# A change to a kernel

A Trainium2 kernel in Tile for eight cores. Each change is traced through the code before it is run; then its result is given, and at the end why.

## The inputs

From the reference program:

~~~python
D_MODEL = 1024
BATCH = 1
SEQ = 256
DEPTH = 2
HEAD_DIM = 64
N_HEADS_A = 4
N_HEADS_B = 6
N_HEADS_C = 6
WIDTH_A = N_HEADS_A * HEAD_DIM
WIDTH_B = N_HEADS_B * HEAD_DIM
WIDTH_C = N_HEADS_C * HEAD_DIM
MIX_WIDTH = WIDTH_A + WIDTH_B + WIDTH_C
DIFF_DIM = HEAD_DIM // 2
ROPE_THETA = 500000.0
ROPE_FRACTION = 4
Q_BLOCK = 128
DILATED_CONFIGS = ((128, 1), (512, 4), (2048, 16))
SW_BLOCK = 64
GRID_W = 64
NA_ROWS_MAX = 8
NA_COLS = 16
D_FF_DENSE = 2816
N_EXPERTS = 8
TOP_K = 2
D_FF_EXPERT = 3584
N_DENSE = (DEPTH + 1) // 2
N_MOE = DEPTH // 2
DEEPNORM_ALPHA = (2 * DEPTH) ** 0.25
DEEPNORM_BETA = (8 * DEPTH) ** -0.25
LN_EPS = 1e-5
NEG = -1e30
kernel_name = 'hybrid_diff_dilated_natten_moe_encoder'
_drawn_inputs = setup_float32
def setup_float32(seed: int = 0) -> dict:
    key = jax.random.key(0)
    ks = jax.random.split(key, 18)
    D = D_MODEL
    f32 = jnp.float32
    def nrm(k, shape, scale):
        return jax.random.normal(k, shape, f32) * scale
    col_scale = np.ones(3 * MIX_WIDTH, np.float32)
    off = 0
    for w in (WIDTH_A, WIDTH_B, WIDTH_C):
        col_scale[off + 2 * w: off + 3 * w] = DEEPNORM_BETA
        off += 3 * w
    return {
        'x': nrm(ks[0], (BATCH, SEQ, D), 1.0),
        'w_in': nrm(ks[1], (DEPTH, D, 3 * MIX_WIDTH), D ** -0.5) * jnp.asarray(col_scale),
        'w_out': nrm(ks[2], (DEPTH, MIX_WIDTH, D), MIX_WIDTH ** -0.5 * DEEPNORM_BETA),
        'beta_mix': 1.0 + nrm(ks[3], (DEPTH, MIX_WIDTH), 0.02),
        'diff_lambda': nrm(ks[4], (DEPTH, 4, DIFF_DIM), 0.1),
        'diff_norm_g': 1.0 + nrm(ks[5], (DEPTH, HEAD_DIM), 0.02),
        'na_rpb': nrm(ks[6], (DEPTH, N_HEADS_C, 2 * NA_ROWS_MAX - 1, 2 * NA_COLS - 1), 0.02),
        'ln1_g': 1.0 + nrm(ks[7], (DEPTH, D), 0.02),
        'ln1_b': nrm(ks[8], (DEPTH, D), 0.02),
        'ln2_g': 1.0 + nrm(ks[9], (DEPTH, D), 0.02),
        'ln2_b': nrm(ks[10], (DEPTH, D), 0.02),
        'ffn_w_gate': nrm(ks[11], (N_DENSE, D, D_FF_DENSE), D ** -0.5),
        'ffn_w_up': nrm(ks[12], (N_DENSE, D, D_FF_DENSE), D ** -0.5),
        'ffn_w_down': nrm(ks[13], (N_DENSE, D_FF_DENSE, D), D_FF_DENSE ** -0.5 * DEEPNORM_BETA),
        'moe_w_router': nrm(ks[14], (N_MOE, D, N_EXPERTS), D ** -0.5),
        'moe_w_gate': nrm(ks[15], (N_MOE, N_EXPERTS, D, D_FF_EXPERT), D ** -0.5),
        'moe_w_up': nrm(ks[16], (N_MOE, N_EXPERTS, D, D_FF_EXPERT), D ** -0.5),
        'moe_w_down': nrm(ks[17], (N_MOE, N_EXPERTS, D_FF_EXPERT, D), D_FF_EXPERT ** -0.5 * DEEPNORM_BETA),
    }
def setup_float32(seed=0):
    import zlib
    import numpy as np
    out = dict(_drawn_inputs(seed))
    spreads = {}
    factors = {'beta_mix': 7.239, 'diff_lambda': 3.895, 'diff_norm_g': 8.0, 'na_rpb': 64.0}
    for name, (base, spread) in spreads.items():
        noise = np.random.default_rng([zlib.crc32(name.encode()), seed]).standard_normal(out[name].shape)
        drawn = base * np.exp(spread * noise) if base else spread * noise
        out[name] = __import__('jax').numpy.asarray(drawn.astype(out[name].dtype))
    for name, factor in factors.items():
        out[name] = (out[name] * factor).astype(out[name].dtype)
    return out
def setup_inputs():
    return {k: jnp.asarray(v).astype(jnp.bfloat16) for k, v in setup_float32(0).items()}
~~~

## The kernel

This version passes the check below. Parts that the changes do not touch are left out, as marked.

~~~python
import math
import numpy as np
import ml_dtypes
import concourse.bass as bass
from concourse import mybir
BF = mybir.dt.bfloat16
F32 = mybir.dt.float32
I32 = mybir.dt.int32
ALU = mybir.AluOpType
AF = mybir.ActivationFunctionType
AX = mybir.AxisListType
ALL = [list(range(8))]
NEG = -1e30
ALPHA = 4 ** 0.25
EPS = 1e-5
GUW = 10752
NMIN = 48
S8 = ("core_a", "core_b", "hbm")
def input_shard_spec():
    return {
        "w_out": (None, S8, None),
        "beta_mix": (None, S8),
        "ffn_w_gate": (None, None, S8),
        "ffn_w_up": (None, None, S8),
        "ffn_w_down": (None, S8, None),
        "moe_w_gate": (None, None, None, S8),
        "moe_w_up": (None, None, None, S8),
        "moe_w_down": (None, None, S8, None),
    }
def _bf(a):
    return np.ascontiguousarray(np.asarray(a, np.float32).astype(ml_dtypes.bfloat16))
def _kind(core):
    return "A" if core < 2 else ("B" if core < 5 else "C")
def _log_table():
    logs = np.log(np.array([1.0, 2.0, 3.0]))
    best = None
    for c in np.linspace(-2, 2, 8001):
        v = (logs + c).astype(np.float32)
        q = v.astype(ml_dtypes.bfloat16).astype(np.float32)
        d = q - v
        err = d.max() - d.min()
        if best is None or err < best[0]:
            best = (err, q)
    return best[1]
def _tables():
# ... lines 46 to 51 left out
    for core in range(8):
# ... lines 53 to 68 left out
        p = np.arange(128)
        isa = 1.0 if kd == "A" else 0.0
        flags[core, :, 0] = isa
        flags[core, :, 1] = EPS if kd == "A" else 1.0
        flags[core, :, 8] = isa / 64.0
        flags[core, :, 12] = EPS * 256
        flags[core, :, 7] = -0.5
        flags[core, :, 2] = 1.0 if kd == "C" else 0.0
        sc = 32 ** -0.5 if kd == "A" else 0.125
        for h in range(2):
            inh = (p // 64) == h
            if kd == "A":
                flags[core, :, 3 + 2 * h] = sc * (inh & ((p % 64) < 32))
                flags[core, :, 4 + 2 * h] = sc * (inh & ((p % 64) >= 32))
            else:
                flags[core, :, 3 + 2 * h] = sc * inh
        t = np.arange(256)
# ... lines 86 to 89 left out
        elif kd == "C":
            cq, ck = (t % 64)[:, None], (t % 64)[None, :]
            st = np.clip(cq - 8, 0, 48)
            full = np.where((ck >= st) & (ck < st + 16), 0.0, NEG)
        else:
            full = np.zeros((256, 256))
        for c in range(2):
            bias[core, :, c] = full[c * 128:(c + 1) * 128][::-1]
    def bits(a):
        return np.ascontiguousarray(a.reshape(8, 128, -1).astype(np.float32)).view(np.uint16)
    tab = np.concatenate([_bf(perm).view(np.uint16), _bf(bias).reshape(8, 128, 512).view(np.uint16), bits(flags), bits(rope)], 2)
    return np.ascontiguousarray(tab).view(np.float32)
def kernel(tc, ins, outs):
    nc = tc.nc
    out = outs[0]
    V, A, G, T = nc.vector, nc.scalar, nc.gpsimd, nc.tensor
# ... lines 106 to 123 left out
    with contextlib.ExitStack() as es:
# ... lines 125 to 127 left out
        mg = es.enter_context(tc.sbuf_pool(name="moeg", bufs=6))
        pm = es.enter_context(tc.psum_pool(name="pm", bufs=4))
        pbs = contextlib.ExitStack()
        pb = pbs.enter_context(tc.psum_pool(name="pbig", bufs=4))
        early = contextlib.ExitStack()
        sp = early.enter_context(tc.sbuf_pool(name="work", bufs=1))
        def after(dma, marker):
            if marker is not None:
                tc.add_manual_dep(dma.ins, marker.ins.name, mybir.DependencyInfo(
                    mybir.DependencyClass.Sync, mybir.DependencyReason.DATA), reason="prefetch")
        def order(ins, prev):
            tc.add_manual_dep(ins.ins, prev.ins.name, mybir.DependencyInfo(
                mybir.DependencyClass.NoSync, mybir.DependencyReason.SCHED_ONLY), reason="order")
        def bcast(outt, int_, **kw):
            with tc.collective(replica_groups=ALL, shared_outs=[outt], sems=1) as cc:
                (recv,) = cc.sems
                inc = cc.remote_dma_broadcast_einops(outt, int_, remote_sem=recv, **kw)
                cc.wait_inc(recv, inc, acquire=[outt])
        SPD = nc.sync.dma_start
# ... lines 147 to 152 left out
        E = [mg.tile([128, GUW], BF, name=f"E{i}", tag="mg") for i in range(2)]
# ... lines 154 to 156 left out
        wdF = E[1][:, 3072:6144].rearrange("p (k f) -> p k f", k=3)
        wo = [E[0][:, 8704:9728], E[1][:, 6144:7168]]
        def load_win(l, j):
            return SPD(wins[l][:, j], ins["w_in"][l].rearrange("(k p) f -> p k f", p=128)[:, :, bass.ds(qoff + j * st, 128)])
        x = ins["x"]
        pidV = nc.vector.partition_id()
        AD = nc.scalar.dma_start
        tiny = cp.tile([128, 1], F32, name="tiny")
        V.memset(tiny[:], 0.0)
        def table(fn, marker=None):
            t_ = sm.tile([128, 1], F32, name="tt")
            a_ = A.activation(t_[:], tiny[:], fn)
            after(a_, marker)
            return a_
        tb0 = table(AF.Exp)
        cb = cp.tile([128, 320], BF, name="cb")
        ident, jrev = cb[:, 0:128], cb[:, 128:256]
        selt = cb[:, 256:320].rearrange("p (c m) -> p c m", c=2)
        xtok = sp.tile([128, 2, 1024], BF, name="xtok", tag="rcv")
        SPD(xtok[:, 0, :], x[0, 0:128, :])
        SPD(cb[:], d_cb[:, :])
        SPD(xtok[:, 1, :], x[0, 128:256, :])
        load_win(0, 1)
        load_win(0, 0)
        tabf = sp.tile([128, 848], F32, name="tab")
        SPD(tabf[:], d_tab[bass.ds(pid, 1), :, :].rearrange("o p f -> (o p) f"))
        tab = tabf[:].bitcast(BF)
        perm = tab[:, 0:128]
        cbias = tab[:, 128:640].rearrange("p (c k) -> p c k", c=2)
        flg = tabf[:, 320:336]
        rope = tabf[:, 336:848].rearrange("p (a f) -> p a f", a=2)
        rt = ins["na_rpb"]
        rpb = [sp.tile([128, 2, 2, 256], BF, name=f"rg{l}") for l in range(2)]
        pidA = nc.scalar.partition_id()
        cheadA = (pidA - 5) * ((pidA + 3) // 8) * 2
        def load_rpb(l, hs, dma=SPD, ch=chead, cs=(0, 1), bs=(0, 1)):
            for h in hs:
                for c in cs:
                    for b in bs:
                        src = bass.AP(rt[0].tensor, (ch + h) * 465 + l * 6 * 465 + (6 - 2 * c + b) * 31 - 48, [[1, 64], [31, 4], [1, 64]])
                        d_ = dma(rpb[l][64 * b:64 * b + 64, h, c, :].rearrange("p (r k) -> p r k", r=4), src)
                        if dma is AD:
                            after(d_, tb0)
            return d_
        load_rpb(0, (0,), AD, cheadA)
        load_win(0, 2)
        load_rpb(0, (1,))
        dl = cp.tile([128, 2, 128], BF, name="dl")
        AD(dl[:], ins["diff_lambda"].rearrange("l a d -> l (a d)").partition_broadcast(128))
        bet = cp.tile([128, 2], BF, name="bet")
        AD(bet[:], ins["beta_mix"].rearrange("l p -> p l"))
        gn = cp.tile([128, 2], BF, name="gn")
        for h in range(2):
            AD(gn[64 * h:64 * h + 64, :], ins["diff_norm_g"].rearrange("l p -> p l"))
        SPD(wo[0], ins["w_out"][0])
        SPD(wgF, ins["ffn_w_gate"][0].rearrange("(k p) f -> p k f", p=128))
        xres_b = sp.tile([128, 256], BF, name="xres_b")
        for q in range(4):
            SPD(xres_b[32 * q:32 * q + 32, :], x[0, bass.ds(pid * 32, 32), 256 * q:256 * q + 256])
        SPD(wuF, ins["ffn_w_up"][0].rearrange("(k p) f -> p k f", p=128))
        selqt = cp.tile([4, 128], BF, name="selqt")
        SPD(selqt[:], d_selq[:, :])
        lnp = sp.tile([4, 4, 2, 256], BF, name="lnp", tag="xa")
        for i, nm in enumerate(("ln1_g", "ln1_b", "ln2_g", "ln2_b")):
            SPD(lnp[:, i], ins[nm].rearrange("l (q f) -> q l f", q=4))
        cf = cp.tile([128, 776], F32, name="cf")
        SPD(cf[:], d_cf[:, :])
        identf, onesb, iota, onesf = cf[:, 0:128], cf[:, 128:256], cf[:, 256:768], cf[:, 768:776]
        SPD(wdF[:, 0:2, :], ins["ffn_w_down"][0, 0:256, :].rearrange("(k p) f -> p k f", p=128))
        SPD(wdF[0:96, 2, :], ins["ffn_w_down"][0, 256:352, :])
        pending = []
        def q_(cost, fn):
            pending.append((cost, fn))
        def issue(budget, marker):
            while pending and pending[0][0] <= budget:
                cost, fn = pending.pop(0)
                budget -= cost
                after(fn(), marker)
        def issue_upto(n, marker):
            while pending and not (len(wgus) == n and pending[0][0] == 1.39 and len(pending) % 6 == 0):
                cost, fn = pending.pop(0)
                after(fn(), marker)
        wr = cp.tile([128, 8, 8], BF, name="wr")
        mb = cp.tile([128, 512], BF, name="mb")
        g2b = cp.tile([128, 2, 128], BF, name="g2b")
        upper, ones_b = mb[:, 0:128], mb[:, 128:256]
        aI = mb[:, 256:512].rearrange("p (i m) -> p i m", i=2)
        wdp = mw.tile([128, 4, 1024], BF, name="wdp")
        wgus = []
        def ld_gu(e, nm, o, h):
            if o == 0 and h == 0:
                w = mg.tile([128, GUW], BF, name="wgu", tag="mg")
                wgus.append(w)
            ks = slice(4 * h, 4 * h + 4)
            wv = wgus[e][:, 0:7680].rearrange("p (k f) -> p k f", k=8)
            d_ = SPD(wv[:, ks, o:o + 448], ins[nm][0, e].rearrange("(k p) f -> p k f", p=128)[:, ks])
            if o and h:
                merges.append((e, lambda wv=wv: G.tensor_copy(wv[:, :, 448:512], wv[:, :, 896:960])))
            return d_
        def ld_dn(e, a, n):
            return SPD(wgus[e][:, 7680:10752].rearrange("p (k f) -> p k f", k=3)[:, a:a + n], ins["moe_w_down"][0, e, a * 128:(a + n) * 128, :].rearrange("(k p) f -> p k f", p=128))
        merges = []
        def merge_upto(e, marker):
            while merges and merges[0][0] <= e:
                m_i = merges.pop(0)[1]()
                after(m_i, marker)
                if "xg" in marks and e > 2:
                    order(m_i, marks["xg"])
        for j in (1, 0, 2):
            q_(1.46, lambda j=j: load_win(1, j))
        q_(0.8, lambda: SPD(wo[1], ins["w_out"][1]))
        for e in range(8):
            for nm, o in (("moe_w_gate", 0), ("moe_w_up", 512)):
                for h in range(2):
                    q_(1.39, lambda e=e, nm=nm, o=o, h=h: ld_gu(e, nm, o, h))
                    if e == 0 and o == 0:
                        for c in range(2):
                            for b in range(2):
                                q_(0.2, lambda h=h, c=c, b=b: load_rpb(1, (h,), cs=(c,), bs=(b,)))
            q_(1.6, lambda e=e: ld_dn(e, 0, 2))
            q_(0.8, lambda e=e: ld_dn(e, 2, 1))
            if e == 2:
                for t in range(2):
                    q_(1.6, lambda t=t: SPD(wdp[64 * t:64 * t + 64], ins["moe_w_down"][0].rearrange("(j two) r d -> two r j d", two=2)[t, 384:448]))
                q_(0.45, lambda: SPD(wr[:], ins["moe_w_router"][0].rearrange("(k p) e -> p k e", p=128)))
                q_(0.36, lambda: SPD(mb[:], d_mb[:, :]))
                for i_, nm in enumerate(("ln2_g", "ln2_b")):
                    q_(0.2, lambda i_=i_, nm=nm: SPD(g2b[:, i_, :], ins[nm][1:2, bass.ds(pid * 128, 128)].rearrange("o d -> (o d)").partition_broadcast(128)))
        zero = cp.tile([128, 128], BF, name="zero")
        zmov = cp.tile([128, 512], BF, name="zmov")
        V.memset(zero[:], 0.0)
        V.memset(zmov[:], 0.0)
        marks = {}
        def warm(n, marker):
            pool_, tg_ = (pm, "m") if marks.get("pb_closed") else (pb, "big")
            wt_ = pool_.tile([128, 512], F32, name="warm", tag=tg_)
            for _ in range(n):
                after(T.matmul(wt_[:], zero[:], zmov[:], start=True, stop=True), marker)
        issue(5.3, None)
        warm(6, None)
        xT = sp.tile([128, 8, 256], BF, name="xT", tag="xc")
        for half in range(2):
            tp = pm.tile([128, 4, 256], BF, name="tp0", tag="m")
            for c in range(2):
                for k in range(4):
                    T.transpose(tp[:, k, c * 128:(c + 1) * 128], xtok[:, c, (half * 4 + k) * 128:(half * 4 + k + 1) * 128], ident)
            mk = V.tensor_copy(xT[:, half * 4:half * 4 + 4, :], tp[:])
            warm(1 + 2 * half, mk)
        nlam, fvec = [], []
        def make_lam(l):
            li = 0.8 - 0.6 * math.exp(-0.3 * l)
            pr = sm.tile([128, 2, 32], F32, name="pr")
            d4 = dl[:, l, :].rearrange("p (a b d) -> p a b d", a=2, b=2)
            V.tensor_tensor(pr[:], d4[:, :, 0, :], d4[:, :, 1, :], op=ALU.mult)
            ss = sm.tile([128, 2], F32, name="ss")
            V.tensor_reduce(ss[:], pr[:], axis=AX.X, op=ALU.add)
            ee = sm.tile([128, 2], F32, name="ee")
            A.activation(ee[:], ss[:], AF.Exp)
            df = sm.tile([128, 1], F32, name="df")
            V.scalar_tensor_tensor(df[:], ee[:, 1:2], -li, ee[:, 0:1], op0=ALU.add, op1=ALU.subtract)
            nl = cp.tile([128, 1], F32, name=f"nlam{l}")
            V.tensor_tensor(nl[:], df[:], flg[:, 0:1], op=ALU.mult)
            nlam.append(nl)
        def finish_lam(l, mk):
            li = 0.8 - 0.6 * math.exp(-0.3 * l)
            t0 = sm.tile([128, 1], F32, name="t0")
            after(V.tensor_scalar(t0[:], gn[:, l:l + 1], 1.0 - li, -1.0, op0=ALU.mult, op1=ALU.add), mk)
            V.tensor_scalar(t0[:], t0[:], flg[:, 0:1], 1.0, op0=ALU.mult, op1=ALU.add)
            fv = cp.tile([128, 1], F32, name=f"fv{l}")
            V.tensor_tensor(fv[:], t0[:], bet[:, l:l + 1], op=ALU.mult)
            fvec.append(fv)
        vx = [sp.tile([128, 2, 2, 65], BF, name=f"vx{i}") for i in range(1)]
        V.memset(vx[0][:, :, :, 64:65], 1.0)
        lnb = sp.tile([128, 4, 2, 256], BF, name="lnb")
        def make_lnb(mk, a):
            for i in range(a, a + 2):
                ps = pm.tile([128, 512], F32, name="ps", tag="m")
                after(T.matmul(ps[:], selqt[:], lnp[:, i].rearrange("p a f -> p (a f)"), start=True, stop=True), mk)
                A.copy(lnb[:, i].rearrange("p a f -> p (a f)"), ps[:])
        mhalf = cp.tile([128, 1], F32, name="mhalf")
        V.memset(mhalf[:], -0.5)
        make_lam(0)
        make_lam(1)
        jrevC = sp.tile([128, 128], BF, name="jrevC")
        V.tensor_scalar(jrevC[:], jrev, flg[:, 2:3], None, op0=ALU.mult)
        def attention(l, mov, stat):
            w = wins[l]
            w_out = wo[l]
            qkr = []
            qk = [pm.tile([128, 256], F32, name="qk%d" % i, tag="m") for i in (1, 0)]
            for half in ((0, 4), (4, 8)) if l else ((0, 8),):
                for i in (1, 0):
                    for k in range(*half):
                        mk = T.matmul(qk[1 - i][:], w[:, i, k, :], mov(k), start=(k == 0), stop=(k == 7))
                        if i == 1 and k == 0:
                            first = mk
            v_ps = pm.tile([128, 2, 128], F32, name="v_ps", tag="m")
            for j, i in enumerate((1, 0)):
                bf = sp.tile([128, 256], BF, name="qkb%d" % i, tag="qkb%d" % i)
                A.copy(bf[:], qk[j][:])
                t1 = sp.tile([128, 256], F32, name="t1", tag="t1%d" % i)
                V.tensor_tensor(t1[:], qk[j][:], rope[:, 0, :], op=ALU.mult)
                rp = pm.tile([128, 256], F32, name="rp", tag="m")
                T.matmul(rp[:], perm, bf[:], start=True, stop=True)
                t2 = sp.tile([128, 256], F32, name="t2", tag="t2%d" % i)
                V.tensor_tensor(t2[:], rp[:], rope[:, 1, :], op=ALU.mult)
                r = sp.tile([128, 256], BF, name="qkr%d" % i, tag="qkr%d" % i)
                V.tensor_tensor(r[:], t1[:], t2[:], op=ALU.add)
                qkr.append(r)
            kr, qr = qkr
            for c in range(2):
                for k in range(8):
                    T.matmul(v_ps[:, c, :], stat(k, c), w[:, 2, k, :], start=(k == 0), stop=(k == 7))
            v_sb = vx[0]
            qm = sp.tile([128, 2, 2, 256], BF, name="qm", tag="qm")
            for m in range(2):
                V.tensor_scalar(qm[:, 0, m, :], qr[:], flg[:, 3 + m:4 + m], None, op0=ALU.mult)
            for m in range(2):
                qm_i = A.activation(qm[:, 1, m, :], qr[:], AF.Copy, scale=flg[:, 5 + m:6 + m])
            A.copy(v_sb[:, :, :, 0:64], v_ps[:].rearrange("p c (h d) -> p c h d", h=2))
            if l == 0:
                finish_lam(0, qm_i)
                finish_lam(1, qm_i)
            p_sb = [sp.tile([128, 2, 2, 256], BF, name="p_sb%d" % h, tag="p_sb%d" % h) for h in range(2)]
            nmx = [[sm.tile([128, 2], F32, name="nmx%d%d" % (h, m)) for m in range(2)] for h in range(2)]
            small = lambda nm: [sm.tile([128, 2], F32, name=nm + str(h)) for h in range(2)]
            s1, an, rs, s0c, ssq, bas, fac = (small(nm) for nm in ("s1", "an", "rs", "s0c", "ssq", "bas", "fac"))
            pT = sp.tile([128, 2, 2, 2, 256], BF, name="pT", tag="pT")
            osq = [sp.tile([128, 64], F32, name="osq%d" % c, tag="osq%d" % c) for c in range(2)]
            o0 = [sp.tile([128, 2, 64], F32, name="o0%d" % h, tag="t1%d" % h) for h in range(2)]
            ow = [sp.tile([128, 2, 64], F32, name="ow%d" % h, tag="t2%d" % h) for h in range(2)]
            on = sp.tile([128, 2, 2, 64], BF, name="on", tag="on")
            ms_ = tc.manual_schedule(engines={mybir.EngineType.DVE, mybir.EngineType.Activation})
            ms_.__enter__()
            pts = {}
            def score(h, m):
                s_ps = pb.tile([128, 2, 256], F32, name="s_ps", tag="big")
                for c in range(2):
                    T.matmul(s_ps[:, c, :], jrev, cbias[:, c, :], start=True, stop=False)
                    T.matmul(s_ps[:, c, :], jrevC[:], rpb[l][:, h, c, :], start=False, stop=False)
                    marks["s"] = T.matmul(s_ps[:, c, :], qm[:, h, m, c * 128:(c + 1) * 128], kr[:], start=False, stop=True)
                V.tensor_reduce(nmx[h][m][:], s_ps[:], axis=AX.X, op=ALU.max, negate=True)
                for c in range(2):
                    A.activation(p_sb[h][:, m, c, :], s_ps[:, c, :], AF.Exp, bias=nmx[h][m][:, c:c + 1])
            def flip(h, m):
                pts[h, m] = pm.tile([128, 2, 256], BF, name="pt_ps", tag="m")
                for c in range(2):
                    for kc in range(2):
                        T.transpose(pts[h, m][:, kc, c * 128:(c + 1) * 128], p_sb[h][:, m, c, kc * 128:(kc + 1) * 128], ident)
                V.tensor_copy(pT[:, h, m], pts[h, m][:])
            o_l = {}
            def weigh(h, m):
                o_l[h, m] = pb.tile([128, 2, 65], F32, name="o_ps", tag="big")
                for c in range(2):
                    for kc in range(2):
                        mko = T.matmul(o_l[h, m][:, c, :], pT[:, h, m, kc, c * 128:(c + 1) * 128], v_sb[:, kc, h, :], start=(kc == 0), stop=(kc == 1))
                return mko
            def first_map(h):
                V.tensor_scalar(an[h][:], o_l[h, 0][:, :, 64], nlam[l][:], None, op0=ALU.mult)
                V.tensor_copy(s1[h][:], o_l[h, 0][:, :, 64])
                V.scalar_tensor_tensor(s0c[h][:], s1[h][:], flg[:, 1:2], s1[h][:], op0=ALU.mult, op1=ALU.mult)
                V.tensor_copy(o0[h][:], o_l[h, 0][:, :, 0:64])
            def mix(h):
                V.reciprocal(rs[h][:], o_l[h, 1][:, :, 64])
                V.tensor_tensor(an[h][:], an[h][:], rs[h][:], op=ALU.mult)
                for c in range(2):
                    V.scalar_tensor_tensor(ow[h][:, c, :], o_l[h, 1][:, c, 0:64], an[h][:, c:c + 1], o0[h][:, c, :], op0=ALU.mult, op1=ALU.add)
            def norm(h):
                for c in range(2):
                    V.scalar_tensor_tensor(osq[c][:], ow[h][:, c, :], 1.0, ow[h][:, c, :], op0=ALU.mult, op1=ALU.mult, accum_out=ssq[h][:, c:c + 1])
                V.scalar_tensor_tensor(bas[h][:], ssq[h][:], flg[:, 8:9], s0c[h][:], op0=ALU.mult, op1=ALU.add)
                G.tensor_tensor(fac[h][:], bas[h][:], mhalf[:].to_broadcast([128, 2]), op=ALU.pow)
            def scale_o(h):
                V.tensor_tensor(on[:, :, h, :], ow[h][:], fac[h][:].rearrange("p (c o) -> p c o", o=1).to_broadcast([128, 2, 64]), op=ALU.mult)
            score(0, 0)
            score(0, 1)
            score(1, 0)
            flip(0, 0)
            score(1, 1)
            warm(2, marks["s"])
            weigh(0, 0)
            flip(0, 1)
            mk = weigh(0, 1)
            warm(2, mk)
            first_map(0)
            flip(1, 0)
            mk = weigh(1, 0)
            warm(2, mk)
            mix(0)
            flip(1, 1)
            mk1 = weigh(1, 1)
            norm(0)
            first_map(1)
            mix(1)
            norm(1)
            scale_o(0)
            warm(10 if l else 8, mk1)
            scale_o(1)
            ot_ps = pm.tile([128, 256], BF, name="ot_ps", tag="m")
            for c in range(2):
                T.transpose(ot_ps[:, c * 128:(c + 1) * 128], on[:, c].rearrange("p h d -> p (h d)"), ident)
            oT = sp.tile([128, 256], BF, name="oT", tag="oT")
            V.tensor_scalar(oT[:], ot_ps[:], fvec[l][:], None, op0=ALU.mult)
            ms_.__exit__(None, None, None)
            return first, lambda c, hf, ps: T.matmul(ps, oT[:, c::2], w_out[:, hf * 512:(hf + 1) * 512], start=True, stop=True)
        def rs_ln(proj, xres, gi, nm, npre, pool=None):
            src = sp.tile([128, 2, 1024], BF, name="src", tag="src")
            for hf in range(2):
                for c in range(2):
                    ps = pm.tile([128, 512], F32, name="part", tag="m")
                    pj_i = proj(c, hf, ps[:])
                    mk = (V.tensor_copy if c == 0 else A.copy)(src[:, c, hf * 512:(hf + 1) * 512], ps[:])
            issue(npre, mk)
            if nm != "b":
                warm(3, pj_i)
            if nm == "c":
                router_bias(mk)
            if nm == "b":
                warm(5, mk)
            if nm == "a":
                make_lnb(mk, 0)
                warm(3, mk)
            rcv = sp.tile([128, 2, 1024], BF, name="rcv" + nm, tag="rcv")
            with tc.collective(replica_groups=ALL, shared_outs=[rcv[:]], sems=2) as cc:
                incs = [cc.remote_dma_broadcast_einops(rcv[:, :, 512 * i:512 * i + 512], src[:, :, 512 * i:512 * i + 512], remote_sem=cc.sems[i], rearrange="R (S t) c f -> S (R t) c f") for i in range(2)]
                for i in range(2):
                    cc.wait_inc(cc.sems[i], incs[i], acquire=[rcv[:, :, 512 * i:512 * i + 512]])
            stp = pm.tile([128, 2], F32, name="stp", tag="m")
            T.matmul(stp[:], onesb, flg[:, 11:13], start=True, stop=False)
            y = pm.tile([128, 256], F32, name="y", tag="m")
            for q in range(4):
                for c in range(2):
                    mky = T.matmul(y[32 * q:32 * q + 32, :], selt[:, c, :], rcv[:, c, 256 * q:256 * q + 256], start=(c == 0), stop=(c == 1))
            marks["src"] = mk
            warm(2 if nm == "b" else 3, mky)
            z = sp.tile([128, 256], F32, name="z", tag="z")
            st2 = sm.tile([128, 2], F32, name="st2")
            V.scalar_tensor_tensor(z[:], xres[:], ALPHA, y[:], op0=ALU.mult, op1=ALU.add, accum_out=st2[:, 0:1])
            junk = sp.tile([128, 256], F32, name="junk", tag="zg")
            A.activation(junk[:], z[:], AF.Square, accum_out=st2[:, 1:2])
            if nm == "c":
                raw_logits(z)
            T.matmul(stp[:], onesb, st2[:], start=False, stop=True)
            var = sm.tile([128, 1], F32, name="var")
            mean = sm.tile([128, 2], F32, name="mean")
            mk = V.tensor_copy(mean[:], stp[:])
            if nm == "a":
                make_lnb(mk, 2)
            if nm != "c":
                warm(3, mk)
            V.scalar_tensor_tensor(var[:], mean[:, 0:1], mean[:, 0:1], mean[:, 1:2], op0=ALU.mult, op1=ALU.subtract, reverse1=True)
            rstd = sm.tile([128, 1], F32, name="rstd" + nm)
            G.tensor_tensor(rstd[:], var[:], mhalf[:], op=ALU.pow)
            g_, b_ = lnb[:, 2 * (gi % 2), gi // 2, :], lnb[:, 2 * (gi % 2) + 1, gi // 2, :]
            zg = sp.tile([128, 256], F32, name="zg", tag="zg")
            V.scalar_tensor_tensor(zg[:], z[:], mean[:, 0:1], g_, op0=ALU.subtract, op1=ALU.mult)
            xb = (pool or sp).tile([128, 256], BF, name="xb", tag="xb")
            def make_xb(mk):
                after(V.scalar_tensor_tensor(xb[:], zg[:], rstd[:], b_, op0=ALU.mult, op1=ALU.add), mk)
            if nm == "c":
                return xb, mean, rstd, make_xb
            make_xb(None)
            def residual():
                xn = (pool or sp).tile([128, 256], F32, name="xn" + nm, tag="xn" + nm)
                V.scalar_tensor_tensor(xn[:], zg[:], rstd[:], b_, op0=ALU.mult, op1=ALU.add)
                return xn
            return xb, residual
        wrf = cp.tile([128, 8, 8], F32, name="wrf")
        iob = cp.tile([128, 256], BF, name="iob")
        lgb = cp.tile([32, 2, 8], F32, name="lgb")
        def router_bias(mk):
            after(G.tensor_copy(iob[:], iota[:, 0:256]), mk)
            tr = []
            for i in range(2):
                t_ps = pm.tile([128, 2, 128], BF, name="t_ps", tag="m")
                for j in range(2):
                    after(T.transpose(t_ps[:, j, :], lnb[:, i, 1, j * 128:(j + 1) * 128], ident), mk)
                t_ = sp.tile([128, 2, 128], BF, name="trp", tag=("xs", "junk2")[i])
                A.copy(t_[:], t_ps[:])
                tr.append(t_)
            gq = tr[0][:].rearrange("p j (q t) -> p q j t", q=4)[:, :, :, 0:8]
            V.tensor_tensor(wrf[:].rearrange("p (q j) e -> p q j e", j=2), wr[:].rearrange("p (q j) e -> p q j e", j=2), gq, op=ALU.mult)
            warm(3, mk)
            lb = pm.tile([32, 2, 8], F32, name="lb", tag="m")
            for i in range(2):
                for k in range(8):
                    q, j = k // 2, k % 2
                    T.matmul(lb[:, i, :], tr[i][:, j, 32 * q:32 * q + 32], wr[:, k, :], start=(k == 0), stop=(k == 7))
            A.copy(lgb[:], lb[:])
        lgp = []
        def raw_logits(z):
            tf_ps = pm.tile([128, 2, 128], F32, name="tf_ps", tag="m")
            for j in range(2):
                T.transpose(tf_ps[:, j, :], z[:, j * 128:(j + 1) * 128], identf)
            zT = mw.tile([128, 2, 128], F32, name="zT")
            marks["zT"] = V.tensor_copy(zT[:], tf_ps[:])
            lg = pm.tile([32, 8], F32, name="lg", tag="m")
            lgp.append((lg, zT))
        def gather_T(xb, nm, need_stat, npre):
            tp = pm.tile([128, 2, 128], BF, name="tp", tag="m")
            for j in range(2):
                T.transpose(tp[:, j, :], xb[:, j * 128:(j + 1) * 128], ident)
            xs = sp.tile([128, 256], BF, name="xs", tag="xs")
            mk = V.tensor_copy(xs[:].rearrange("p (q j t) -> p j q t", q=4, j=2), tp[:].rearrange("p j (q t) -> p j q t", q=4))
            issue(npre, mk)
            warm(4 if nm == "a" else 3, mk)
            xa = sp.tile([128, 8, 256], BF, name="xa" + nm, tag="xa")
            with tc.collective(replica_groups=ALL, shared_outs=[xa[:]], sems=2) as cc:
                incs = [cc.remote_dma_broadcast_einops(xa[:, :, 128 * i:128 * i + 128], xs[:, 128 * i:128 * i + 128], remote_sem=cc.sems[i], repeat="R p f -> S p R f") for i in range(2)]
                for i in range(2):
                    cc.wait_inc(cc.sems[i], incs[i], acquire=[xa[:, :, 128 * i:128 * i + 128]])
            mov = lambda k: xa[:, :, k * 32:(k + 1) * 32]
            if not need_stat:
                return mov, None
            xc = sp.tile([128, 8, 256], BF, name="xc" + nm, tag="xc")
            xav = xa[:].rearrange("p r (k t) -> p k r t", k=8)
            for i in range(4):
                (A.copy if i == 3 else V.tensor_copy)(xc[:, 2 * i:2 * i + 2, :].rearrange("p k (r t) -> p k r t", r=8), xav[:, 2 * i:2 * i + 2])
            stat = lambda k, c: xc[:, k, c * 128:(c + 1) * 128]
            return mov, stat
        _, proj = attention(0, lambda k: xT[:, k, :], lambda k, c: xT[:, k, c * 128:(c + 1) * 128])
        xres0 = sp.tile([128, 256], F32, name="xres0", tag="xres0")
# ... lines 579 to 582 left out
        hF = sp.tile([128, 3, 256], BF, name="hF")
        hps = [pm.tile([128, 2, 256], F32, name="hp", tag="m") for _ in range(3)]
        hqs = [pb.tile([128, 2, 256], F32, name="hq", tag="big") for _ in range(3)]
        for half in range(2):
            for fc in range(3):
                n = 128 if fc < 2 else 96
                for wt, hp in ((wgF, hps[fc]), (wuF, hqs[fc])):
                    for k in range(4 * half, 4 * half + 4):
                        T.matmul(hp[0:n, 0, :], wt[:, k, fc * 128:fc * 128 + n], mov(k), start=(k == 0), stop=(k == 7))
        for fc in range(3):
            n = 128 if fc < 2 else 96
            hp, hq = hps[fc], hqs[fc]
            th = sp.tile([128, 256], F32, name="th", tag=("z", "th1")[fc % 2])
            lastsilu = A.activation(th[0:n, :], hp[0:n, 0, :], AF.Silu)
            V.tensor_tensor(hF[0:n, fc, :], th[0:n, :], hq[0:n, 0, :], op=ALU.mult)
        table(AF.Exp, lastsilu)
        def proj_ffn(c, hf, ps):
            for fc in range(3):
                n = 128 if fc < 2 else 96
                T.matmul(ps, hF[0:n, fc, c::2], wdF[0:n, fc, hf * 512:(hf + 1) * 512], start=(fc == 0), stop=(fc == 2))
        xb, res = rs_ln(proj_ffn, xn, 1, "b", 6.0)
        mov, stat = gather_T(xb, "b", True, 18.0)
# ... lines 605 to 608 left out
        for k in range(8):
            q, j = k // 2, k % 2
            T.matmul(lg[:], zT[:, j, 32 * q:32 * q + 32], wrf[:, k, :], start=(k == 0), stop=(k == 7))
        warm(4, marks["zT"])
        lgs = sm.tile([32, 8], F32, name="lgs")
        V.scalar_tensor_tensor(lgs[:], lgb[:, 0, :], meanc[0:32, 0:1], lg[:], op0=ALU.mult, op1=ALU.subtract, reverse1=True)
        mk = V.scalar_tensor_tensor(lgs[:], lgs[:], rstdc[0:32, :], lgb[:, 1, :], op0=ALU.mult, op1=ALU.add)
        make_xb(mk)
        cl = cp.tile([128, 2, 8], F32, name="cl")
        xt1 = mw.tile([128, 2, 1024], BF, name="xt1")
# ... lines 619 to 630 left out
        sp = es.enter_context(tc.sbuf_pool(name="moe", bufs=1))
        GU = []
        for i in range(4):
            t = pg.tile([128, 2, 256], F32, name=f"gu{i}")
            GU.append(t)
        def zero_gu(ts, mk):
            for t in ts:
                after(T.matmul(t[:].rearrange("p a f -> p (a f)"), zero[:], mb[:], start=True, stop=True), mk)
        zero_gu(GU, mk)
        m8 = sm.tile([128, 2, 8], F32, name="m8")
        M = sm.tile([128, 2, 8], BF, name="M")
        for c in range(2):
            V.max(m8[:, c, :], cl[:, c, :])
        mk = V.tensor_tensor(M[:], cl[:], m8[:, :, 1:2].to_broadcast([128, 2, 8]), op=ALU.is_ge)
        issue_upto(6, mk)
        warm(2, mk)
        Mc = sm.tile([128, 8], F32, name="Mc")
        V.tensor_tensor(Mc[:], M[:, 0, :], M[:, 1, :], op=ALU.add)
        Eb = sm.tile([128, 16], BF, name="Eb")
        V.memset(Eb[:], 0.0)
        eb_i = V.tensor_tensor_scan(Eb[:, 1:9], onesf[:, 0:8], Mc[:], 0.0, op0=ALU.mult, op1=ALU.add)
        nm1 = sm.tile([128, 2], F32, name="nm1")
        after(V.tensor_scalar(nm1[:], m8[:, :, 0], -1.0, None, op0=ALU.mult), eb_i)
        ca = sm.tile([128, 2, 8], F32, name="ca")
# ... lines 655 to 657 left out
        pos = pm.tile([128, 2, 8], F32, name="pos", tag="m")
        cnt = pm.tile([128, 16], F32, name="cnt", tag="m")
# ... lines 660 to 666 left out
        pm1 = sm.tile([128, 2, 8], F32, name="pm1")
        mkp = V.scalar_tensor_tensor(pm1[:], pos[:], 1.0, M[:], op0=ALU.add, op1=ALU.mult)
        ci = sp.tile([1, 16], I32, name="ci")
        V.tensor_scalar(ci[:, 8:16], cnt[0:1, 8:16], float(NMIN), 256.0, op0=ALU.max, op1=ALU.min)
        V.tensor_scalar(ci[:, 0:8], cnt[0:1, 0:8], 0.0, 512.0, op0=ALU.max, op1=ALU.min)
        warm(4, mkp)
        hl = sm.tile([128, 2, 2, 2], F32, name="hl")
        ph, pl = hl[:, 0, 0, :], hl[:, 0, 1, :]
# ... lines 675 to 677 left out
        P = sp.tile([128, 2, 512], BF, name="P", tag="obP")
        P2 = sp.tile([128, 2, 512], BF, name="P2")
# ... lines 680 to 687 left out
        xgp = sp.tile([128, 8, 768], BF, name="xgp", tag="xgp")
        Y = [pm.tile([128, 2, 256], F32, name="yacc", tag="m") for _ in range(4)]
        def gather(sh, kps):
            for kp in kps:
                gp = Y[kp]
                for kk in range(2):
                    k = 2 * kp + kk
                    for c in range(2):
                        marks["gu"] = T.matmul(gp[:, kk, :], xt1[:, c, k * 128:(k + 1) * 128], P[:, c, sh * 256:sh * 256 + 256], start=(c == 0), stop=(c == 1))
                cp_i = (V.tensor_copy if kp % 2 == 0 else A.copy)(xgp[:, 2 * kp:2 * kp + 2, sh * 256:sh * 256 + 256], gp[:])
                if kp % 2 == 0:
                    order(cp_i, marks["P1"])
# ... lines 700 to 704 left out
        PGT = sp.tile([128, 4, 2, 128], BF, name="PGT")
        gs = sp.tile([128, 4], F32, name="gs")
        ghb = sp.tile([128, 2, 2], BF, name="ghb")
        xr = cp.tile([128, 2, 128], F32, name="xr")
        def gates(mk):
            after(V.tensor_tensor(ca[:], ca[:], M[:], op=ALU.mult), mk)
            gh = sm.tile([128, 2], F32, name="gh")
            den = sm.tile([128, 2], F32, name="den")
            gj = sm.tile([128, 8], F32, name="gj")
# ... lines 714 to 723 left out
        def regs(ap, eng, lo, hi):
            return nc.values_load_multi_w_load_instructions(
                ap, engines=[eng], min_val=lo, max_val=hi,
                skip_runtime_bounds_check_because="clamped to this range on the vector engine")[1]
        ET = mybir.EngineType
# ... lines 729 to 732 left out
        ypk = sp.tile([128, 8, 768], BF, name="ypk")
        h_all = [sp.tile([128, 4, 256], BF, name=f"h{i}") for i in range(2)]
# ... lines 735 to 738 left out
        def make_xg(e):
            if e < 8 and e not in xgs:
                xgs[e] = sp.tile([128, 8, 256], BF, name="xgs", tag="xgs%d" % (e % 3))
                if e <= 1:
                    V.tensor_copy(xgs[e][:], xgp[:, :, bass.ds(oV[e], 256)])
                else:
                    marks["xg"] = G.tensor_copy(xgs[e][:], xgp[:, :, bass.ds(oG[e], 256)])
        def gate_up(e):
# ... lines 747 to 751 left out
            h = h_all[e % 2]
            lo = slice(0, 64) if e % 2 == 0 else slice(64, 128)
            for pr in range(2):
                gt, us = GU[2 * pr], GU[2 * pr + 1]
                if pr == 0:
                    parts = ((gt, 0, 0), (gt, 1, 128), (us, 0, 512), (us, 1, 640))
                else:
                    parts = ((gt, 1, 384), (gt, 0, 256), (us, 0, 768))
                for t, j, s0 in parts:
                    for k in range(8):
                        marks["gu"] = T.matmul(t[:, j, :].shape_from_register(r), w[:, k * 960 + s0:k * 960 + s0 + 128], xg[:, k, 0:256].shape_from_register(r), start=(k == 0), stop=(k == 7))
                sg = sp.tile([128, 2, 256], F32, name="sg", tag="sg%d" % pr)
                if pr == 0:
                    A.activation(sg[:], gt[:, 0:2, :], AF.Silu)
                    V.tensor_tensor(h[:, 0:2, :], sg[:], us[:], op=ALU.mult)
                else:
                    A.activation(sg[64:128, 1, :], gt[0:64, 1, :], AF.Silu)
                    marks["sg"] = A.activation(sg[:, 0, :], gt[:, 0, :], AF.Silu)
# ... lines 770 to 772 left out
        def down(e, r):
            w = wgus[e]
            h = h_all[e % 2]
            for hf in range(2):
                for d2 in range(2):
                    yp = Y[2 * hf + d2]
                    last = e == 7 and hf == 1 and d2 == 1
                    for dd in range(2):
                        d = hf * 4 + 2 * d2 + dd
                        for fc in range(4):
                            lw = w[:, 7680 + fc * 1024 + d * 128:7680 + fc * 1024 + (d + 1) * 128] if fc < 3 else wdp[:, e // 2, d * 128:(d + 1) * 128]
                            yp_last[0] = T.matmul((GU[0][:, 0, :] if last and dd else yp[:, dd, :]).shape_from_register(r), lw, h[:, fc, :].shape_from_register(r), start=(fc == 0), stop=(fc == 3))
                    o = oA[e] if hf == 0 else oV[e]
                    if last:
                        V.tensor_copy(ypk[:, 6:7, bass.ds(oV[e], 256)], yp[:, 0:1])
                        A.copy(ypk[:, 7:8, bass.ds(oA[e], 256)], GU[0][:, 0:1, :])
                        continue
                    (A.copy if hf == 0 else V.tensor_copy)(ypk[:, 4 * hf + 2 * d2:4 * hf + 2 * d2 + 2, bass.ds(o, 256)], yp[:])
        prev = None
        for e in range(8):
# ... lines 793 to 804 left out
        rya = [sp.tile([128, 8, 256], BF, name=f"rya{i}", tag=("xgs0", "xgs1")[i]) for i in range(2)]
# ... lines 806 to 810 left out
        pgt_ps = pm.tile([128, 4, 2, 128], BF, name="pgt_ps", tag="m")
        gs_ps = pm.tile([128, 4], F32, name="gs_ps", tag="m")
# ... lines 813 to 820 left out
        A.copy(gs[:], gs_ps[:])
        warm(6, yp_last[0])
        ys = sp.tile([128, 4, 128], BF, name="ys")
        for i in range(4):
            acc = pm.tile([128, 128], F32, name="acc", tag="m")
            for R in range(8):
                T.matmul(acc[:], ryq[i][:, R, :], ident, start=(R == 0), stop=(R == 7))
            if i % 2:
                V.tensor_scalar(ys[:, i, :], acc[:], gs[:, i:i + 1], None, op0=ALU.mult)
            else:
                A.activation(ys[:, i, :], acc[:], AF.Copy, scale=gs[:, i:i + 1])
        f_ps = [pm.tile([128, 128], F32, name="f_ps", tag="m") for _ in range(2)]
        zf = sp.tile([128, 2, 128], F32, name="zf")
        zq = sp.tile([128, 2, 128], F32, name="zq")
        stf = sp.tile([128, 2, 2], F32, name="stf")
        for c in range(2):
# ... lines 837 to 839 left out
            if c == 0:
                A.activation(zq[:, c, :], zf[:, c, :], AF.Square, accum_out=stf[:, 1, c:c + 1])
            else:
                V.scalar_tensor_tensor(zq[:, c, :], zf[:, c, :], 1.0, zf[:, c, :], op0=ALU.mult, op1=ALU.mult, accum_out=stf[:, 1, c:c + 1])
        sta = sp.tile([128, 8, 4], F32, name="sta")
        bcast(sta[:], stf[:].rearrange("p a c -> p (a c)"), repeat="R p f -> S p R f")
        sts = sp.tile([128, 4], F32, name="sts")
        V.tensor_reduce(sts[:], sta[:].rearrange("p r f -> p f r"), axis=AX.X, op=ALU.add)
        fmean = sp.tile([128, 2], F32, name="fmean")
        A.mul(fmean[:], sts[:, 0:2], 1.0 / 1024)
        m2 = sp.tile([128, 2], F32, name="m2")
        V.scalar_tensor_tensor(m2[:], sts[:, 0:2], -1.0 / 1024, sts[:, 0:2], op0=ALU.mult, op1=ALU.mult)
        V.scalar_tensor_tensor(m2[:], sts[:, 2:4], 1024.0 * EPS, m2[:], op0=ALU.add, op1=ALU.add)
        rstd = sp.tile([128, 2], F32, name="frstd")
        rc_i = V.reciprocal(m2[:], m2[:])
        A.activation(rstd[:], m2[:], AF.Sqrt)
        fs = sp.tile([128, 2, 128], BF, name="fs")
# ... lines 857 to 860 left out
        fa = sp.tile([128, 2, 8, 128], BF, name="fa", tag="xgs2")
# ... lines 862 to 869 left out
~~~

## The check

Each version is built for the chip and then run in the instruction-level simulator with its race detector on. The run must end, and the outputs must be finite and agree with the reference within bounds. A version can fail by a data race, a semaphore race, a deadlock, NaN or inf, wrong values, a read of memory that it has not written, or a refusal by the build. The simulator fills memory that was never written with NaN and refuses most reads of bytes that still belong to an earlier tile. Tile gives a tile its slot at its first write; tiles of one tag take their slots in the order in which the code first writes them, while other ready work may be reordered; a deadlock over slots is found when the kernel is built.

## Change 1, to the kernel above

~~~diff
--- before.py
+++ after.py
@@ -216,7 +216,7 @@
         SPD(wuF, ins["ffn_w_up"][0].rearrange("(k p) f -> p k f", p=128))
         selqt = cp.tile([4, 128], BF, name="selqt")
         SPD(selqt[:], d_selq[:, :])
-        lnp = sp.tile([4, 4, 2, 256], BF, name="lnp", tag="xa")
+        lnp = sp.tile([4, 4, 2, 256], BF, name="lnp", tag="src")
         for i, nm in enumerate(("ln1_g", "ln1_b", "ln2_g", "ln2_b")):
             SPD(lnp[:, i], ins[nm].rearrange("l (q f) -> q l f", q=4))
         cf = cp.tile([128, 776], F32, name="cf")
@@ -328,9 +328,9 @@
         vx = [sp.tile([128, 2, 2, 65], BF, name=f"vx{i}") for i in range(1)]
         V.memset(vx[0][:, :, :, 64:65], 1.0)
         lnb = sp.tile([128, 4, 2, 256], BF, name="lnb")
-        def make_lnb(mk, a):
-            for i in range(a, a + 2):
-                ps = pm.tile([128, 512], F32, name="ps", tag="m")
+        def make_lnb(mk):
+            for i in range(4):
+                ps = pb.tile([128, 512], F32, name="ps", tag="big")
                 after(T.matmul(ps[:], selqt[:], lnp[:, i].rearrange("p a f -> p (a f)"), start=True, stop=True), mk)
                 A.copy(lnb[:, i].rearrange("p a f -> p (a f)"), ps[:])
         mhalf = cp.tile([128, 1], F32, name="mhalf")
@@ -451,6 +451,8 @@
             norm(1)
             scale_o(0)
             warm(10 if l else 8, mk1)
+            if l == 0:
+                make_lnb(mk1)
             scale_o(1)
             ot_ps = pm.tile([128, 256], BF, name="ot_ps", tag="m")
             for c in range(2):
@@ -474,8 +476,7 @@
             if nm == "b":
                 warm(5, mk)
             if nm == "a":
-                make_lnb(mk, 0)
-                warm(3, mk)
+                warm(4, mk)
             rcv = sp.tile([128, 2, 1024], BF, name="rcv" + nm, tag="rcv")
             with tc.collective(replica_groups=ALL, shared_outs=[rcv[:]], sems=2) as cc:
                 incs = [cc.remote_dma_broadcast_einops(rcv[:, :, 512 * i:512 * i + 512], src[:, :, 512 * i:512 * i + 512], remote_sem=cc.sems[i], rearrange="R (S t) c f -> S (R t) c f") for i in range(2)]
@@ -500,10 +501,8 @@
             var = sm.tile([128, 1], F32, name="var")
             mean = sm.tile([128, 2], F32, name="mean")
             mk = V.tensor_copy(mean[:], stp[:])
-            if nm == "a":
-                make_lnb(mk, 2)
             if nm != "c":
-                warm(3, mk)
+                warm(4 if nm == "a" else 3, mk)
             V.scalar_tensor_tensor(var[:], mean[:, 0:1], mean[:, 0:1], mean[:, 1:2], op0=ALU.mult, op1=ALU.subtract, reverse1=True)
             rstd = sm.tile([128, 1], F32, name="rstd" + nm)
             G.tensor_tensor(rstd[:], var[:], mhalf[:], op=ALU.pow)
~~~

### Trace

1. The diff, hunk by hunk.
 - Hunk 1: `lnp`, `[4, 4, 2, 256]` BF, moves from tag "xa" to tag "src" of pool "work" (bufs=1).
 - Hunk 2: `make_lnb` loses its argument `a` and runs `i` from 0 to 3. `ps` moves from `pm` tag "m" to `pb` tag "big".
 - Hunk 3: `attention` calls `make_lnb(mk1)` when `l == 0`, after `warm(10 if l else 8, mk1)` and before `scale_o(1)`.
 - Hunk 4: `rs_ln` "a" loses `make_lnb(mk, 0)`, and its `warm(3, mk)` becomes `warm(4, mk)`.
 - Hunk 5: `rs_ln` "a" loses `make_lnb(mk, 2)`, and the following warm takes 4 matmuls for "a".

2. Space. Per partition `lnp` takes 4·2·256·2 = 4096 bytes. `src`, `[128, 2, 1024]` BF, also takes 4096, and so does `xa`. Tags "src" and "xa" both keep their maximum of 4096 bytes, so SBUF does not grow. `ps`, `[128, 512]` F32, is 2048 bytes, one bank; the other "big" tiles, such as `s_ps`, take one bank each too. Four slots of `pm` and four of `pb` still make eight banks.

3. Tag "src": could `src` be written over `lnp` before `lnp` is read, or could `lnp` hold the slot for ever?
 - `lnp` is first written by `SPD(lnp[:, i], ...)` in the prologue, ahead of everything else with this tag. The slot is empty then, so the DMAs wait for no release.
 - Its only printed readers are the four matmuls in `make_lnb`, all now issued inside `attention(0, ...)`.
 - The next tile of the tag is `src` in `rs_ln`, first written by `V.tensor_copy ... (src[:, c, ...], ps[:])`. That call needs the `proj` returned by `attention(0, ...)`, so its code comes after all four readers. Tile's release of `lnp` depends on those matmuls, and the copy waits for it.
 - The matmuls need only `selqt`, `lnp`, `mk1` and a bank. None depends on `src`, so no cycle forms. With the old placement inside `rs_ln`, after `src` was written, this tag would have trapped itself. Both old calls are gone, which closes the point.

4. Tag "xa": what waits left with `lnp`? `xa` in `gather_T` used to follow `lnp` and had to wait for the four matmuls. Now the first "xa" tile on the printed lines is the one of `gather_T` "a". Peers write into it under `tc.collective(... shared_outs=[xa[:]], sems=2)`, and local reads follow `cc.wait_inc(..., acquire=[...])`. The slot has no earlier tenant, so a remote write arriving as early as the collective allows can destroy nothing. The semaphores and increments of that collective are unchanged. The later `xa` tiles still follow the earlier ones through the same tag.

5. Names at the time of the call. `make_lnb` is defined before `attention`; `selqt`, `lnp`, `lnb` and `pb` are bound before that. `mk1` is assigned by `mk1 = weigh(1, 1)`, whose `return mko` gives the last matmul. The function now takes one argument, and the only printed call passes one. The lines around the first `rs_ln` call, 579 to 582, are not shown; no conclusion is taken from them.

6. Slots of tag "big" in `attention(0)`. Do four `ps` tiles find slots? First writes in code order are: four `s_ps`, `warm`, o00, o01, `warm`, o10, `warm`, o11, `warm`, then ps0 to ps3.
 - Each `s_ps` is freed by its `V.tensor_reduce` and its two Exp activations, all earlier in code.
 - o00 is freed by `first_map(0)`, o01 by `mix(0)`, o10 by `first_map(1)` and o11 by `mix(1)`. Each of these calls stands before `make_lnb`.
 - A `warm` tile has no reader and is freed after its matmuls.
 - For the worst moment, suppose o10 and o11 are both live beside the last `warm`. One slot remains for ps0. ps1 to ps3 take slots freed by `warm`, by `first_map(1)`, by `mix(1)`, or by the `A.copy` of an earlier `ps`.
 No release needed by a `ps` tile stands after it in code.

7. The manual schedule fixes the order of Vector and Scalar work between `ms_.__enter__()` and `__exit__`. Could the four new `A.copy` calls block it?
 - On Scalar, the preceding instructions in the block are the eight Exp calls of `score`, and the copies follow them. Each copy waits for one matmul, which waits for `mk1` and a bank.
 - `mk1` needs `pT[:, 1, 1]`, from `flip(1, 1)`, whose Vector copy stands before `norm(0)`. It also needs the Exp results, which are earlier on Scalar.
 - On Vector, `scale_o(1)` needs `fac[1]`, from the Pool power in `norm(1)`. It needs nothing from Scalar's copies.
 - The next Vector work is `oT`, from `ot_ps` in `pm`; that bank is not contested by `ps` any more.
 Each engine's wait points to earlier work, so the order has no loop.

8. The dependence `after(T.matmul(...), mk1)` joins two TensorE instructions. `warm(8, mk1)` directly above makes the same kind of edge. Its source precedes its target in code, so the edge cannot run backwards.

9. Legality and PSUM. The stationary `selqt` is `[4, 128]`; the moving `lnp[:, i]` is 4 by 512, starting at partition 0. The output is `[128, 512]` F32, exactly one bank, and one matmul with `start=True, stop=True` covers it. The Trainium skill's PSUM page says such a first matmul clears the written bits of that whole bank. No other group is open there: the slot is owned by `ps` alone, and the earlier "big" tiles ended their groups with `stop=True`. Scalar may read PSUM and write BF to SBUF, and the copy waits for the matmul.

10. `lnb` readers. `g_` and `b_` in `rs_ln` use `lnb[:, 0]` to `lnb[:, 3]`. For "a", `gi // 2` selects layer 0; `router_bias` later reads `lnb[:, i, 1, ...]`. Middle trip `i = 2`: matmul of `lnp[:, 2]`, copy to `lnb[:, 2]`. All four slices, both layers, are written in `attention(0)`, before any reader in code. `lnb` has its own tag, so the earlier write overwrites nothing. The four prologue DMAs fill all of `lnp`, and the data wait covers them.

11. Removed waits in `rs_ln` "a". The two removed calls ordered nothing but `lnb` and their banks. `warm(4, mk)` writes private banks from `zero` and `zmov`, both set by memset. `pb` must be open: the `hq` tiles take `pb` after this point, so it is. The second `warm` hangs on `mk`, the copy of `stp`, as before.

12. Weighing. No step found a lost wait, a slot cycle or an unwritten read. The riskiest new access is the first `src` write over `lnp`'s bytes; it is closed by the call `make_lnb(mk1)` standing inside `attention`, ahead of `rs_ln`, with the release carried by the tag. The remaining doubt is in unseen builder behaviour around the four bank turnovers in the manual block. The forecast is a pass.

Verdict before the run: it passes the check (chance of passing: 91 in 100).

### Result

The version passed the check.

## Why change 1 passed

A near version deadlocked:

~~~text
concourse.bass_interp.DeadlockException: Deadlock detected!
Tile xT_192 (needed by I-202, InstTensorCopy from kernel.py::303) is waiting for a slot of tag 'xc' of pool 'work' (bufs=1); all of that tag's slots are held by lnp_164.
If the tiles on a line above must be live at the same time, raise bufs= for their tag or give some of them another tag.
Core 0, ins I-204, InstMatmult from kernel.py::294 deadlocked waiting for instruction I-202, InstTensorCopy from kernel.py::303 to complete in instruction I-204
Core 0, ins I-216, InstMatmult from kernel.py::294 deadlocked waiting for instruction I-214, InstTensorCopy from kernel.py::303 to complete in instruction I-216
[cut]
~~~

From that version to this one:

~~~diff
--- before.py
+++ after.py
@@ -217,5 +217,5 @@
         selqt = cp.tile([4, 128], BF, name="selqt")
         SPD(selqt[:], d_selq[:, :])
-        lnp = sp.tile([4, 4, 2, 256], BF, name="lnp", tag="xc")
+        lnp = sp.tile([4, 4, 2, 256], BF, name="lnp", tag="src")
         for i, nm in enumerate(("ln1_g", "ln1_b", "ln2_g", "ln2_b")):
             SPD(lnp[:, i], ins[nm].rearrange("l (q f) -> q l f", q=4))
@@ -329,7 +329,7 @@
         V.memset(vx[0][:, :, :, 64:65], 1.0)
         lnb = sp.tile([128, 4, 2, 256], BF, name="lnb")
-        def make_lnb(mk, a):
-            for i in range(a, a + 2):
-                ps = pm.tile([128, 512], F32, name="ps", tag="m")
+        def make_lnb(mk):
+            for i in range(4):
+                ps = pb.tile([128, 512], F32, name="ps", tag="big")
                 after(T.matmul(ps[:], selqt[:], lnp[:, i].rearrange("p a f -> p (a f)"), start=True, stop=True), mk)
                 A.copy(lnb[:, i].rearrange("p a f -> p (a f)"), ps[:])
@@ -452,4 +452,6 @@
             scale_o(0)
             warm(10 if l else 8, mk1)
+            if l == 0:
+                make_lnb(mk1)
             scale_o(1)
             ot_ps = pm.tile([128, 256], BF, name="ot_ps", tag="m")
@@ -475,6 +477,5 @@
                 warm(5, mk)
             if nm == "a":
-                make_lnb(mk, 0)
-                warm(3, mk)
+                warm(4, mk)
             rcv = sp.tile([128, 2, 1024], BF, name="rcv" + nm, tag="rcv")
             with tc.collective(replica_groups=ALL, shared_outs=[rcv[:]], sems=2) as cc:
@@ -501,8 +502,6 @@
             mean = sm.tile([128, 2], F32, name="mean")
             mk = V.tensor_copy(mean[:], stp[:])
-            if nm == "a":
-                make_lnb(mk, 2)
             if nm != "c":
-                warm(3, mk)
+                warm(4 if nm == "a" else 3, mk)
             V.scalar_tensor_tensor(var[:], mean[:, 0:1], mean[:, 0:1], mean[:, 1:2], op0=ALU.mult, op1=ALU.subtract, reverse1=True)
             rstd = sm.tile([128, 1], F32, name="rstd" + nm)
~~~

The change could most easily have broken at the shared slot: `lnp` now holds the single slot of tag "src", which `rs_ln` needs for `src`. It holds because all four readers of `lnp` now stand in `make_lnb(mk1)`, inside `attention(0, ...)`, before `rs_ln` is called. With bufs=1 the first write of `src`, by `V.tensor_copy` or `A.copy`, waits for those four matmuls, and nothing they need depends on `src`.

The near version shows the opposite order. It put `lnp` on tag "xc", where `xT` comes next, and kept its readers in `rs_ln`. The message names the pair: `xT_192` waits for a slot of tag 'xc' held by `lnp_164`. Two readers stood behind marker `mk`, the copy out of the projection, and the other two behind the later copy of `stp`; both copies come after attention and so after `xT`. `lnp` could not be released, and `xT` could not be written.

Both the tag and the place of the readers differ here. Tag "src" with the old `make_lnb(mk, 0)` would likely also deadlock, since `mk` is itself a write of `src` (not run).

The rule, that a tile's slot is freed only after its last reader, comes from the message and Tile's release of a tile after all its accessors.

On a chip. No chip run of this version is shown, and a pass in the simulator leaves that open.

The trace in hindsight. Step 3 decided it: the four readers of `lnp` precede the first write of `src`, and the old calls there would have trapped the tag. The near run shows that trap on "xc".

Step 11 is false in "The two removed calls ordered nothing but `lnb` and their banks": through the tag "xa" they also held back the first `xa`, as step 4 itself says.

Step 6 is true: its list of "big" tiles, four `s_ps`, four `o_ps`, four `warm` and four `ps`, follows the code and omits none, and every release that a `ps` needs stands earlier in code.

The pass settles the doubt about the bank turnovers in the manual block, for the simulator. Lines 579 to 582 were left out and not relied on.

To carry over. When a tile is moved to another single-slot tag, check that its last reader, with the marker that reader waits for, comes before the first write of the next tile of that tag.
